# A change to a kernel

A Trainium2 kernel in raw Bass. Each change is traced through the code before it is run; then its result is given, and at the end why.

## The inputs

From the reference program:

~~~python
D_MODEL = 1024
BATCH = 1
SEQ = 256
DEPTH = 2
CTX_LEN = 256
GRID_W = 64
ROPE_BASE = 10000.0
NORM_EPS = 1e-6
LN_EPS = 1e-5
NEG_INF = -1e30
N_MOD = 9
FFN_RES = 0.5
D_FF = 2816
A_HEADS = 8
A_KV_HEADS = 2
A_HEAD_DIM = 64
A_WINDOW = 128
A_BLOCK = 128
B_CH = 512
B_KERNEL = 31
A_Q_W = A_HEADS * A_HEAD_DIM
A_KV_W = A_KV_HEADS * A_HEAD_DIM
AB_IN_W = A_Q_W + 2 * A_KV_W + 2 * B_CH
AB_OUT_W = A_Q_W + B_CH
C_HEADS = 8
C_Q_LORA = 256
C_KV_LORA = 256
C_NOPE = 128
C_ROPE = 64
C_V = 128
C_BLOCK = 128
kernel_name = "hybrid_prefix_dit_macaron_block"
_drawn_inputs = setup_inputs
def setup_inputs(seed: int = 0) -> dict:
    key = jax.random.key(seed)
    ks = jax.random.split(key, 32)
    f32 = jnp.float32
    n_even = (DEPTH + 1) // 2
    n_odd = DEPTH // 2
    def w(k, shape, fan_in, gain=1.0):
        return jax.random.normal(k, shape, f32) * (gain * fan_in ** -0.5)
    def ones_noise(k, shape):
        return 1.0 + 0.02 * jax.random.normal(k, shape, f32)
    def small(k, shape):
        return 0.02 * jax.random.normal(k, shape, f32)
    return {
        "x": jax.random.normal(ks[0], (BATCH, SEQ, D_MODEL), f32),
        "c": jax.random.normal(ks[1], (BATCH, D_MODEL), f32),
        "ctx": jax.random.normal(ks[2], (BATCH, CTX_LEN, D_MODEL), f32),
        "c_ctx": jax.random.normal(ks[3], (D_MODEL,), f32),
        "w_mod": w(ks[4], (DEPTH, D_MODEL, N_MOD * D_MODEL), D_MODEL, 0.5),
        "b_mod": small(ks[5], (DEPTH, N_MOD * D_MODEL)),
        "g_norm": ones_noise(ks[6], (DEPTH, 3, D_MODEL)),
        "ffn_w_in": w(ks[7], (DEPTH, 2, D_MODEL, 2 * D_FF), D_MODEL),
        "ffn_w_out": w(ks[8], (DEPTH, 2, D_FF, D_MODEL), D_FF),
        "ab_w_in": w(ks[9], (n_even, D_MODEL, AB_IN_W), D_MODEL),
        "a_sink": 0.5 * jax.random.normal(ks[10], (n_even, A_HEADS), f32),
        "b_w_dw": w(ks[11], (n_even, B_KERNEL, B_CH), B_KERNEL),
        "b_b_dw": small(ks[12], (n_even, B_CH)),
        "b_ln_g": ones_noise(ks[13], (n_even, B_CH)),
        "b_ln_b": small(ks[14], (n_even, B_CH)),
        "ab_w_out": w(ks[15], (n_even, AB_OUT_W, D_MODEL), AB_OUT_W),
        "c_w_dq": w(ks[16], (n_odd, D_MODEL, C_Q_LORA), D_MODEL),
        "c_g_q": ones_noise(ks[17], (n_odd, C_Q_LORA)),
        "c_w_uq": w(ks[18], (n_odd, C_Q_LORA, C_HEADS * (C_NOPE + C_ROPE)), C_Q_LORA),
        "c_w_dkv": w(ks[19], (n_odd, D_MODEL, C_KV_LORA + C_ROPE), D_MODEL),
        "c_g_kv": ones_noise(ks[20], (n_odd, C_KV_LORA)),
        "c_w_uk": w(ks[21], (n_odd, C_KV_LORA, C_HEADS * C_NOPE), C_KV_LORA),
        "c_w_uv": w(ks[22], (n_odd, C_KV_LORA, C_HEADS * C_V), C_KV_LORA),
        "c_w_o": w(ks[23], (n_odd, C_HEADS * C_V, D_MODEL), C_HEADS * C_V),
        "g_final": ones_noise(ks[24], (D_MODEL,)),
    }
def setup_inputs(seed=0):
    import zlib
    import numpy as np
    out = dict(_drawn_inputs(seed))
    spreads = {}
    factors = {'b_mod': 2.697,
     'g_norm': 8.0,
     'a_sink': 8.0,
     'b_b_dw': 28.725,
     'b_ln_g': 37.213,
     'b_ln_b': 41.964,
     'c_g_q': 8.0,
     'c_g_kv': 22.354,
     'g_final': 23.341}
    for name, (base, spread) in spreads.items():
        noise = np.random.default_rng([zlib.crc32(name.encode()), seed]).standard_normal(out[name].shape)
        drawn = base * np.exp(spread * noise) if base else spread * noise
        out[name] = __import__('jax').numpy.asarray(drawn.astype(out[name].dtype))
    for name, factor in factors.items():
        out[name] = (out[name] * factor).astype(out[name].dtype)
    return out
~~~

## The kernel

This version passes the check below. Parts that the changes do not touch are left out, as marked.

~~~python
from contextlib import ExitStack
import numpy as np
import concourse.bass as bass
from concourse import mybir
P = 128
D = 1024
DT = D // P
LAT, CTX = 256, 256
TOK = LAT + CTX
D_FF = 2816
GROUPS = (8, 8, 6)
SLAB = 2048
HALF = SLAB // 2
HEADS = 8
A_DIM, A_KV, B_CH, TAPS = 64, 2, 512, 31
CT = B_CH // P
# ... lines 17 to 23 left out
FFN_SLABS = sum(g + 4 for g in GROUPS)
W_FFN0 = 0
W_AB = W_FFN0 + FFN_SLABS
W_FFN1 = W_AB + 7 + 4
# ... lines 28 to 42 left out
CALL = {n: i for i, n in enumerate(NORMS)}
NORM_BASE = {}
_n = 0
for _name in NORMS:
    NORM_BASE[_name] = _n
    _n += NORM_TILES.get(_name, DT)
# ... lines 49 to 51 left out
V_LNG = V_BDW + CT
V_LNB = V_LNG + CT
V_GQ = V_LNB + CT
# ... lines 55 to 57 left out
N_VEC = V_WDW + CT * TAPS
C_ID, C_MASK, C_COS, C_SIN = 0, P, 3 * P, 3 * P + LAT
N_CONST = C_SIN + LAT
def build(nc, tokens, cond, cond_cols, vecs, consts, wmod, wstream, out):
# ... lines 62 to 64 left out
    with ExitStack() as ctx:
# ... lines 66 to 70 left out
        a_hi = sb("a_hi", [P, DT, TOK], F32R)
        a_lo = sb("a_lo", [P, DT, TOK], F32R)
        h_hi = sb("h_hi", [P, 8, TOK], F32R)
        h_lo = sb("h_lo", [P, 8, TOK], F32R)
# ... lines 75 to 78 left out
        work = sb("work", [P, 4, TOK])
# ... lines 80 to 109 left out
        with ExitStack() as first:
            mring = sb("mring", [P, 4, D], where=first)
            cb = sb("cb", [P, 2, D], where=first)
            unread = sb("unread", [P, D], mybir.dt.bfloat16, where=first)
            ypad = sb("ypad", [P, CT, 2, LAT + 2 * PAD], where=first)
        q_hi = sb("q_hi", [P, 7, TOK], F32R)
        q_lo = sb("q_lo", [P, 7, TOK], F32R)
        l_hi = sb("l_hi", [P, 3, TOK], F32R)
        l_lo = sb("l_lo", [P, 3, TOK], F32R)
        conv = spare[:].rearrange("p (c n) -> p c n", c=CT)
        ident = cst[:, C_ID:C_ID + P]
        cos, sin = cst[:, C_COS:C_COS + LAT], cst[:, C_SIN:C_SIN + LAT]
# ... lines 122 to 127 stand in the diff
        OUTB = 4
        S_BANK, PT_BANK, O_BANK, LN_BANK, NORM_BANK = (1, 4, 5), (6, 7), (0, 3), 2, 6
        in_tok = sem("in_tok")
        in_cond = sem("in_cond")
        in_rows = sem("in_rows")
        in_small = sem("in_small")
        raw_loaded = [sem(f"raw_loaded{i}") for i in range(2)]
        hi_ready = sem("hi_ready")
        lo_ready = sem("lo_ready")
        lo2_ready = sem("lo2_ready")
        both_split = sem("both_split")
        slab_done = sem("slab_done")
# ... lines 140 to 164 left out
        glu_done = sem("glu_done")
# ... lines 166 to 169 left out
        step_done = sem("step_done")
# ... lines 171 to 173 left out
        piece_lo = sem("piece_lo")
# ... lines 175 to 183 left out
        v_copy = sem("v_copy")
        ot_hi = sem("ot_hi")
        ot_lo = sem("ot_lo")
        ln_sum = sem("ln_sum")
        ln_mean = sem("ln_mean")
        ln_cent = sem("ln_cent")
        stat_sq = sem("stat_sq")
        stat_add = sem("stat_add")
        stat_ready = sem("stat_ready")
        lat_copy = sem("lat_copy")
        y_ready = sem("y_ready")
        stored = sem("stored")
# ... lines 196 to 204 stand in the diff
            return (1, n + 1) if n < TAPS - 1 else (3, n - (TAPS - 1) + OWN_TAPS)
        def tap_slot(n):
# ... lines 207 to 218 stand in the diff
        MLA_SIGNAL, n_step = [], 2
        for i in range(len(MLA_STEPS)):
            ends = {1: W_MLA + 3, 3: W_MLA + 4, 7: W_MLA + 5, 11: W_MLA + 6}.get(i)
            if ends is None:
                n_step += 1
                MLA_SIGNAL.append((step_done, n_step))
            else:
                MLA_SIGNAL.append((slab_done, ends))
        MLA_PIECES, MLA_PIECES_BY = [], []
        for i, parts in enumerate(MLA_STEPS):
            for t, (kind, n) in enumerate(parts):
                bank = ps[2 * (i % 2) + t]
                if kind == "kr":
                    piece = (bank, *cols(q_hi, q_lo, 6), ((0, LAT),), MLA_SIGNAL[i])
                elif kind == "q":
                    piece = (bank, *cols(q_hi, q_lo, n), ((0, LAT), (LAT, TOK)) if n >= 4 else (), MLA_SIGNAL[i])
                elif kind == "kn":
                    piece = (bank, *cols(a_hi, a_lo, n), (), MLA_SIGNAL[i])
                else:
                    piece = (bank, *cols(h_hi, h_lo, n), (), MLA_SIGNAL[i])
                MLA_PIECES.append(piece)
            MLA_PIECES_BY.append(len(AB_PIECES) + len(MLA_PIECES))
        N_AB = len(AB_PIECES)
        ROPE_INDEX = {}
        CTX_INDEX = {}
        for j, p in enumerate(AB_PIECES + MLA_PIECES):
# ... lines 245 to 248 left out
        def units(order):
            found, at = [], 0
            for h, qts in order:
                found.append((h, qts, at))
# ... lines 253 to 260 left out
        def spans(qts):
            n = TOK // len(qts)
            return [(qt, key0, i * n, n) for i, (qt, key0) in enumerate(qts)]
# ... lines 264 to 277 left out
        def _(sp):
            def slab(w, slot, wait=None):
                if wait is not None:
                    sp.wait_ge(lo_ready, wait)
                sp.dma_start(raw[:, slot], wstream[ds(w, 1)].rearrange("a p n -> p (a n)")) \
                  .then_inc(raw_loaded[slot], 16)
            def mod_tile(n, slot, wait=None):
                if wait is not None:
                    sp.wait_ge(mod_dots, wait)
                sp.dma_start(mring[:, slot], wmod[ds(n, 1)].rearrange("a p n -> p (a n)")) \
                  .then_inc(mod_loaded[slot], 16)
# ... lines 289 to 349 left out
        def _(pool):
            pool.memset(ones[:], 1.0).then_inc(gp_const, 1)
            pool.memset(ypad[:], 0.0).then_inc(gp_const, 1)
            def split_lo(w, slot, width=SLAB):
                pool.wait_ge(hi_ready, w + 1)
                pool.tensor_tensor(w_lo[:, slot, 0:width], raw[:, slot, 0:width],
                                   w_hi[:, slot, 0:width].bitcast(F32), ALU.subtract).then_inc(lo_ready, 1)
# ... lines 357 to 371 left out
            loop(0, W_AB + 2)
            for c in range(7):
                split_lo(W_AB + 2 + c, (W_AB + c) % 2)
                add_taps(ADDS_AFTER[c], ADDS_AFTER[c + 1])
            add_taps(ADDS_AFTER[7], CONV_ADDS)
            loop(W_AB + 9, W_FFN3)
            with pool.Fori(W_FFN3, N_SLABS - 1, 2) as w:
                for j in range(2):
                    split_lo(w + j, (W_FFN3 + j) % 2, HALF)
# ... lines 381 to 384 left out
        def _(act):
            def split_hi(w, slot, base, i=None):
                value = 16 * (base // 2 + 1)
                act.wait_ge(raw_loaded[slot], value if i is None else i * 16 + value)
                act.activation(w_hi[:, slot], raw[:, slot], ACT.Copy).then_inc(hi_ready, 1)
# ... lines 390 to 402 left out
            def modulated(name, s, nt):
                streams = nt // LAT
                def emit(k):
                    for dst, those in ((full[:, k % 2], 1), (a_hi[:, k], streams)):
# ... lines 407 to 412 left out
            def ffn(s, name, nt, next_norm, after_norm=None):
# ... lines 414 to 417 left out
                for g, size in enumerate(GROUPS):
                    with act.Fori(0, size - 1, 2) as i:
                        for j in range(2):
                            act.wait_ge(slab_done, i + (w + j + 1))
                            act.wait_ge(raw_loaded[(w + j) % 2], i * 8 + 16 * ((w + j + 2) // 2 + 1))
                            act.activation(w_hi[:, (w + j) % 2], raw[:, (w + j) % 2],
                                           ACT.Copy).then_inc(hi_ready, 1)
# ... lines 425 to 427 left out
                            act.activation(h_hi[:, ds(i + j, 1), 0:nt].rearrange("p a n -> p (a n)"),
                                           prod[:, (f + j) % 2, 0:nt], ACT.Copy).then_inc(hhi_ready, 1)
                    w, f = w + size, f + size
                    last = g == len(GROUPS) - 1
                    def out_step(j, i=None, split=True):
# ... lines 433 to 436 left out
                        if split:
                            act.wait_ge(slab_done, k(w + j + 1))
                            value = 16 * ((w + j + 2) // 2 + 1)
                            act.wait_ge(raw_loaded[(w + j) % 2], value if i is None else i * 8 + value)
                            act.activation(w_hi[:, (w + j) % 2], raw[:, (w + j) % 2],
                                           ACT.Copy).then_inc(hi_ready, 1)
# ... lines 443 to 453 left out
            def pieces(j, piece, base_wait=None):
                src, hi, _, runs, (s, value) = piece
                act.wait_ge(s, value)
                if runs:
                    r = ROPE_INDEX[j]
                    if len(runs) == 1:
                        if j >= 2:
                            act.wait_ge(piece_lo, j - 1)
                        act.activation(full[:, r % 2, LAT:TOK], src[:, LAT:TOK], ACT.Copy).then_inc(rope_ctx, 1)
                    act.wait_ge(rope_full, r + 1)
                    act.activation(hi, full[:, r % 2], ACT.Copy).then_inc(piece_hi, 1)
                else:
                    act.activation(hi, src[:], ACT.Copy).then_inc(piece_hi, 1)
            def attention(units, u0, sink, factor, pt_hi_buf, out_to, beside=None):
                for i in range(len(units) + 5):
                    if i < len(units):
# ... lines 470 to 474 left out
                        for n, (_, _, c0, width) in enumerate(spans(qts)):
# ... lines 476 to 484 left out
                    if 2 <= i < len(units) + 2:
# ... lines 486 to 489 left out
                        act.activation(pt_unit(pt_hi_buf, e, units[e][1]), pt_bank(e, units[e][1]),
                                       ACT.Copy).then_inc(pt_hi, 1)
                    if i >= 6 and i % 2 == 0:
                        p = (i - 6) // 2
                        act.wait_ge(pv_done, u0 // 2 + p + 1)
                        for rows, c, dst in out_to(a_hi, p):
                            last = act.activation(dst, ps[O_BANK[p % 2]][rows, c], ACT.Copy)
                        last.then_inc(ot_hi, 1)
            def mixer_out(w, b, nt, next_norm):
                for j in range(4):
# ... lines 500 to 502 left out
                    act.wait_ge(slab_done, w + j + 1)
                    split_hi(w + j + 2, (w + j) % 2, w + j + 2)
# ... lines 505 to 511 left out
            act.activation(ident_r[:], ident, ACT.Copy).then_inc(act_const, 1)
            act.activation(mask_r[:], cst[:, C_MASK:C_MASK + 2 * P].rearrange("p (a n) -> p a n", a=2),
                           ACT.Copy).then_inc(act_const, 1)
            split_hi(0, 0, 0)
            split_hi(1, 1, 1)
# ... lines 517 to 520 left out
            def tap_products(first, last):
                for n in range(first, last):
                    c, tap = add_tap(n)
                    if n >= 3:
                        act.wait_ge(tap_add, n - 2)
                    act.activation(tap_slot(n).rearrange("p (v n) -> p v n", v=2), ypad[:, c, :, tap:tap + LAT],
                                   ACT.Copy, scale=vec[:, V_WDW + c * TAPS + tap:V_WDW + c * TAPS + tap + 1]) \
                       .then_inc(tap_prod, 1)
            w = W_AB
            for c in range(CT):
                act.wait_ge(slab_done, w + c + 1)
                split_hi(w + c + 2, (w + c) % 2, w + c + 2)
                if c >= 2:
                    act.wait_ge(glu_done, c - 1)
                act.activation(sil[:, c % 2], ps[2 * (c % 2) + 1][:], ACT.Sigmoid).then_inc(glu_sig, 1)
                if c == 1:
                    act.wait_ge(glu_done, c + 1)
                    act.wait_ge(normed, NORM_BASE["ab"] + DT)
                    act.activation(conv[:, c].rearrange("p (v n) -> p v n", v=2), ypad[:, c, :, 0:LAT], ACT.Identity,
# ... lines 540 to 558 stand in the diff
                if i in (LN_UNIT + 3, LN_UNIT + 4):
                    for c in (0, 1) if i == LN_UNIT + 3 else (2, 3):
                        act.wait_ge(ln_cent, c + 1)
                        if c >= 2:
                            act.wait_ge(stat_add, 1)
                        act.activation(sq[:, c % 2], conv[:, c], ACT.Square).then_inc(stat_sq, 1)
            attention(AB_UNITS, 0, True, A_DIM ** -0.5, AB_PT[0], ab_out, ab_beside)
            def ln_emit(k):
                for dst in (full[:, k % 2], a_hi[:, 4 + k]):
                    last = act.activation(dst, xn[:, k % 2], ACT.Silu, bias=vec[:, V_LNB + k:V_LNB + k + 1],
                                          scale=vec[:, V_LNG + k:V_LNG + k + 1])
                last.then_inc(nhi_ready, 1)
            norm_apply("ln", CT, ln_emit)
            mixer_out(W_AB + 7, B_AB, TOK, "ffn1")
# ... lines 573 to 576 left out
            for i, nt in ((0, LAT), (1, TOK)):
                act.wait_ge(slab_done, w + i + 1)
                for t in range(2):
                    dst = spare[:, t * LAT:(t + 1) * LAT] if i == 0 else spare[:, (1 + t) * TOK:(2 + t) * TOK]
                    act.activation(dst, ps[2 * i + t][:, 0:nt], ACT.Copy).then_inc(lat_copy, 1)
# ... lines 582 to 584 left out
                split_hi(w + i + 2, (w + i) % 2, w + i + 2)
            def lora_emit(g, nt, dst):
                def emit(k):
                    gcol = vec[:, g + k:g + k + 1]
                    act.activation(full[:, k % 2, 0:nt], xn[:, k % 2, 0:nt], ACT.Copy, scale=gcol)
                    act.activation(dst(k), xn[:, k % 2, 0:nt], ACT.Copy, scale=gcol).then_inc(nhi_ready, 1)
# ... lines 591 to 594 left out
            j = N_AB
            for i, parts in enumerate(MLA_STEPS):
                for _ in parts:
                    pieces(j, MLA_PIECES[j - N_AB])
                    j += 1
                if MLA_SIGNAL[i][0] is slab_done:
                    x = MLA_SIGNAL[i][1] - 1
                    split_hi(x + 2, x % 2, x + 2)
# ... lines 603 to 606 left out
            for k in range(DT):
                act.wait_ge(xn_ready, base + k + 1)
                act.activation(spare[:, k * LAT:(k + 1) * LAT], xn[:, k % 2, 0:LAT], ACT.Copy,
                               scale=vec[:, V_GF + k:V_GF + k + 1]).then_inc(y_ready, 1)
        @block.vector
        def _(dve):
# ... lines 613 to 617 left out
            def mod_dot(slot, value, n):
                dve.wait_ge(mod_loaded[slot], value)
                dve.wait_ge(mod_first, n + 1)
                dve.tensor_tensor_reduce(unread[:], mring[:, slot], cb[:, 0], 1.0, 0.0,
                                         ALU.mult, ALU.add, stage[:, 0, slot:slot + 1]).then_inc(mod_first, 1)
                dve.tensor_tensor_reduce(mring[:, slot], mring[:, slot], cb[:, 1], 1.0, 0.0, ALU.mult, ALU.add,
                                         stage[:, 1, slot:slot + 1]).then_inc(mod_dots, 1)
# ... lines 625 to 655 left out
            def rsqrt(name, bank, nt, inv_n, eps):
# ... lines 657 to 669 left out
                dve.tensor_tensor(diag[:, 0:c], ident.unsqueeze(1).to_broadcast([P, c, P]),
                                  ry[:, 0:c].unsqueeze(2).to_broadcast([P, c, P]), ALU.mult).then_inc(diag_ready, 1)
            def norm_apply(name, bank, tiles, nt, src, dst_hi, dst_lo, context=None):
                base = NORM_BASE[name]
                dve.wait_ge(rstd_bc, CALL[name] + 1)
                for k in range(tiles + 1):
# ... lines 676 to 678 left out
                    if k >= 1:
# ... lines 680 to 684 left out
                        dve.tensor_tensor(dst_lo(e), full[:, e % 2, 0:nt], dst_hi(e).bitcast(F32),
                                          ALU.subtract).then_inc(normed, 1)
                    if context is not None and k < tiles:
# ... lines 688 to 690 left out
                        dve.tensor_scalar(full[:, k % 2, LAT:TOK], xn[:, k % 2, LAT:TOK], context[1](k),
                                          context[0](k), ALU.mult, ALU.add).then_inc(chain, 1)
            def residual_norm(name, nt, modulation=None):
# ... lines 694 to 697 left out
                norm_apply(name, NORM_BANK, DT, nt, lambda k: xT[:, k, 0:nt], lambda k: a_hi[:, k, 0:nt],
                           lambda k: a_lo[:, k, 0:nt],
                           [lambda k, x=x: x[:, s, 1, k:k + 1] for x in (shift, scale)] if nt == TOK else None)
            def out_tiles(s, b, w, j, nt, i=None):
                k = (lambda x: x) if i is None else (lambda x: i + x)
                for t in range(2):
                    dve.wait_ge(*((slab_done, k(w + j + 1)) if t else (tile0_done, k(b + j + 1))))
                    bank = ps[OUTB + 2 * ((b + j) % 2) + t]
                    m = 2 * j + t if i is None else i * 2 + (2 * j + t)
                    for v in range(nt // LAT):
# ... lines 708 to 712 left out
                        last = dve.scalar_tensor_tensor(out=x, in0=bank[:, c], scalar=g, in1=x,
                                                        op0=ALU.mult, op1=ALU.add)
                    last.then_inc(out_free[t], 1)
            def split_lo2(w, slot, i=None):
                dve.wait_ge(hi_ready, w + 1 if i is None else i + (w + 1))
                dve.tensor_tensor(w_lo[:, slot, HALF:SLAB], raw[:, slot, HALF:SLAB],
                                  w_hi[:, slot, HALF:SLAB].bitcast(F32), ALU.subtract).then_inc(lo2_ready, 1)
            def ffn(s, name, nt, next_norm, n0=0, modulation=None, finals=()):
# ... lines 721 to 727 left out
                for g, size in enumerate(GROUPS):
                    with dve.Fori(0, size - 1, 2) as i:
                        for j in range(2):
                            slot = (f + j) % 2
# ... lines 732 to 734 left out
                            dve.tensor_tensor(prod[:, slot, 0:nt], sil[:, slot, 0:nt], ps[2 * slot + 1][:, 0:nt],
# ... lines 736 to 739 left out
                            hi = h_hi[:, ds(i + j, 1), 0:nt].rearrange("p a n -> p (a n)").bitcast(F32)
                            lo = h_lo[:, ds(i + j, 1), 0:nt].rearrange("p a n -> p (a n)")
                            dve.tensor_tensor(lo, prod[:, slot, 0:nt], hi, ALU.subtract).then_inc(hid_ready, 1)
# ... lines 743 to 789 left out
            def pieces(j, piece):
                src, hi, lo, runs, (s, value) = piece
                dve.wait_ge(s, value)
                if runs:
                    r = ROPE_INDEX[j]
                    if len(runs) == 1:
                        dve.wait_ge(rope_ctx, CTX_INDEX[j] + 1)
                    for n, (c0, c1) in enumerate(runs):
                        ins = rotate(src[:, c0:c1], full[:, r % 2, c0:c1])
                        if n == len(runs) - 1:
                            ins.then_inc(rope_full, 1)
                        else:
                            link(ins)
                    whole = full[:, r % 2]
                else:
                    whole = src[:]
                dve.wait_ge(piece_hi, j + 1)
                dve.tensor_tensor(lo, whole, hi.bitcast(F32), ALU.subtract).then_inc(piece_lo, 1)
# ... lines 808 to 820 left out
            def attention(units, u0, sink, factor, pt_hi_buf, pt_lo_buf, out_to, beside=None):
                for i in range(len(units) + 6):
# ... lines 823 to 834 left out
                    if 1 <= i < len(units) + 1:
# ... lines 836 to 845 left out
                        for n in range(len(qts)):
                            last = dve.tensor_scalar(rdiag[:, e % 2, n], ident, rinv[:, at + n:at + n + 1], None,
# ... lines 848 to 857 left out
                    if i >= 7 and i % 2:
                        p = (i - 7) // 2
                        dve.wait_ge(ot_hi, u0 // 2 + p + 1)
                        for (rows, c, lo), (_, _, hi) in zip(out_to(a_lo, p), out_to(a_hi, p)):
                            last = dve.tensor_tensor(lo, ps[O_BANK[p % 2]][rows, c], hi.bitcast(F32), ALU.subtract)
# ... lines 863 to 879 left out
            def mod_to_rows(c):
                dve.wait_ge(mod_dots, DT * (c + 1))
                dve.tensor_copy(work[0:2, 2 * c], ps[2 * c][0:2, :])
                dve.tensor_copy(work[0:2, 2 * c + 1], ps[2 * c + 1][0:2, :]).then_inc(mod_rows, 1)
# ... lines 884 to 892 left out
                finalize(0, 0, ("shift", "scale"))
                link(dve.tensor_scalar(nsink[:], vec[:, V_SINK:V_SINK + HEADS], -1.0, None, ALU.mult))
            n0 = ffn(0, "ffn0", TOK, "ab", MOD_FIRST, first_modulation, ((0, 0, ("gate",)), (0, 1)))
            dve.wait_ge(mod_cols, n0)
            residual_norm("ab", TOK)
            finalize(0, 2)
            dve.wait_ge(gp_const, 2)
            for c in range(CT):
                dve.wait_ge(glu_sig, c + 1)
                dve.tensor_tensor(ypad[:, c, :, PAD:PAD + LAT], ps[2 * (c % 2)][:].rearrange("p (v n) -> p v n", v=2),
                                  sil[:, c % 2].rearrange("p (v n) -> p v n", v=2), ALU.mult).then_inc(glu_done, 1)
# ... lines 904 to 916 stand in the diff
                    link(dve.tensor_tensor(ss[:, 0], conv[:, 0], conv[:, 1], ALU.add))
                    link(dve.tensor_tensor(ss[:, 1], conv[:, 2], conv[:, 3], ALU.add))
                    dve.tensor_tensor(ss[:, 0], ss[:, 0], ss[:, 1], ALU.add).then_inc(ln_sum, 1)
                if i in (LN_UNIT + 2, LN_UNIT + 3):
                    dve.wait_ge(ln_mean, 1)
                    for c in (0, 1) if i == LN_UNIT + 2 else (2, 3):
                        dve.scalar_tensor_tensor(out=conv[:, c], in0=ps[LN_BANK][:], scalar=-1.0 / B_CH,
                                                 in1=conv[:, c], op0=ALU.mult, op1=ALU.add).then_inc(ln_cent, 1)
                if i == LN_UNIT + 4:
                    dve.wait_ge(stat_sq, 2)
                    dve.tensor_tensor(ss[:, 0], sq[:, 0], sq[:, 1], ALU.add).then_inc(stat_add, 1)
                if i == LN_UNIT + 5:
                    dve.wait_ge(stat_sq, 4)
                    link(dve.tensor_tensor(ss[:, 1], sq[:, 0], sq[:, 1], ALU.add))
                    dve.wait_ge(stat_add, 1)
                    dve.tensor_tensor(ss[:, 0], ss[:, 0], ss[:, 1], ALU.add).then_inc(stat_add, 1)
                if i == LN_UNIT + 6:
                    rsqrt("ln", LN_BANK, TOK, 1.0 / B_CH, LN_EPS)
            attention(AB_UNITS, 0, True, A_DIM ** -0.5, *AB_PT, ab_out, ab_beside)
            norm_apply("ln", LN_BANK, CT, TOK, lambda k: conv[:, k], lambda k: a_hi[:, 4 + k], lambda k: a_lo[:, 4 + k])
            mixer_out(1, W_AB + 7, B_AB, TOK, "ffn1")
# ... lines 938 to 943 left out
            for i, nt in ((0, LAT), (1, TOK)):
                dve.wait_ge(stat_sq, CT + 2 * i + 2)
# ... lines 946 to 954 left out
            for j in range(len(MLA_PIECES)):
                pieces(N_AB + j, MLA_PIECES[j])
# ... lines 957 to 967 left out
        def _(pe):
            def passes(dst, lhs_hi, lhs_lo, rhs_hi, rhs_lo, start, stop):
                pe.matmul(dst, lhs_lo, rhs_hi, start=start, stop=False, skip_group_check=True)
                pe.matmul(dst, lhs_hi, rhs_lo, start=False, stop=False, skip_group_check=True)
                return pe.matmul(dst, lhs_hi, rhs_hi, start=False, stop=stop, skip_group_check=True)
            def weights(slot, c0, n=P):
                return w_hi[:, slot, c0:c0 + n], w_lo[:, slot, c0:c0 + n]
            def two_tiles(slot, banks, nt, name=None):
                for k in range(DT):
                    if name is not None:
                        pe.wait_ge(normed, NORM_BASE[name] + k + 1)
                    for t in range(2):
                        last = passes(ps[banks[t]][:, 0:nt], *weights(slot, t * HALF + k * P),
                                      a_hi[:, k, 0:nt], a_lo[:, k, 0:nt], k == 0, k == DT - 1)
                return last
# ... lines 983 to 998 left out
            def out_slab(b, slot, j, kt, hi, lo, nt, w, i=None, waits=None):
                k0 = (lambda x: x) if i is None else (lambda x: i + x)
                pe.wait_ge(lo_ready, k0(w + j + 1))
                if w >= W_FFN3:
                    pe.wait_ge(lo2_ready, k0(w + j + 1 - W_FFN3))
                for t in range(2):
                    pe.wait_ge(out_free[t], k0(b + j + 1))
                    for k in range(kt):
                        if waits is not None and t == 0:
                            waits(k)
                        last = passes(ps[OUTB + 2 * ((b + j) % 2) + t][:, 0:nt],
                                      *weights(slot, (t * kt + k) * P), hi[:, k, 0:nt], lo[:, k, 0:nt],
                                      k == 0, k == kt - 1)
                    last.then_inc(slab_done if t else tile0_done, 1)
            def ffn(s, name, nt):
# ... lines 1014 to 1016 left out
                for g, size in enumerate(GROUPS):
                    with pe.Fori(0, size - 1, 2) as i:
                        for j in range(2):
                            pe.wait_ge(lo_ready, i + (w + j + 1))
# ... lines 1021 to 1024 left out
                            two_tiles((w + j) % 2, (2 * p, 2 * p + 1), nt,
                                      name if g == 0 and j == 0 else None).then_inc(slab_done, 1)
# ... lines 1027 to 1030 left out
                    with pe.Fori(0, 3, 2) as i:
                        for j in range(2):
                            out_slab(b, (w + j) % 2, j, size, h_hi, h_lo, nt, w, i, hidden if j == 0 else None)
                    w, b = w + 4, b + 4
            def attention(units, u0, chunks, mask, v, pt_buf, beside=None):
                for i in range(len(units) + 5):
                    if i < len(units):
# ... lines 1038 to 1041 left out
                        for qt, key0, c0, width in spans(qts):
                            parts = chunks(h, qt, key0)
                            for n, part in enumerate(parts):
                                last = passes(bank[:, c0:c0 + width], *part, n == 0, n == len(parts) - 1)
# ... lines 1046 to 1052 left out
                    if i >= 5 and i % 2:
# ... lines 1054 to 1060 left out
                        for k in range(tiles):
                            at = [x[p % 2].rearrange("p a n -> p (a n)")[:, 2 * k * n:2 * (k + 1) * n]
                                  for x in pt_buf]
                            last = passes(ps[O_BANK[p % 2]][:, 0:2 * n], *v(h, qts[0][1] // P + k), *at,
# ... lines 1065 to 1081 left out
            def turn_modulation(c):
# ... lines 1083 to 1085 left out
                for m in range(DT):
                    last = pe.transpose(ps[OUTB + c][:, 2 * m:2 * m + 2],
                                        work[0:2, 2 * c + m // 4, (m % 4) * P:(m % 4 + 1) * P], ident[0:2, 0:2])
# ... lines 1089 to 1094 left out
                    last = pe.matmul(ps[2 * c + m][0:2, :], ccol[:, k], mring[:, n % 4, m * 512:(m + 1) * 512],
                                     start=k == 0, stop=k == DT - 1)
                last.then_inc(mod_dots, 1)
                if n == MOD_FIRST - 5:
                    pe.wait_ge(ss_sum[1], 5)
                    token_colsum(NORM_BANK, ss[:, 0], TOK)
                if n == MOD_FIRST - 2:
                    token_spread("ffn0", NORM_BANK, TOK)
                if n in (DT + 2, MOD_FIRST - 1):
                    turn_modulation(0 if n < MOD_FIRST - 1 else 1)
            pe.wait_ge(act_const, 2)
# ... lines 1106 to 1131 stand in the diff
                return [(*q, h_hi[r, 4, k0:TOK], h_lo[r, 4, k0:TOK])]
# ... lines 1133 to 1138 stand in the diff
                if i == LN_UNIT + 6:
                    pe.wait_ge(stat_add, 2)
                    token_colsum(LN_BANK, ss[:, 0], TOK)
            attention(AB_UNITS, 0, ab_chunks, True, ab_v, AB_PT, ab_beside)
            token_spread("ln", LN_BANK, TOK)
            def mixer_out(b, w, nt, inputs):
                for j in range(4):
                    out_slab(b, (w + j) % 2, j, DT, a_hi, a_lo, nt, w, None, inputs if j == 0 else None)
            def ab_inputs(k):
                if k < 4:
                    pe.wait_ge(ot_lo, 3 * (k + 1))
                else:
                    pe.wait_ge(normed, NORM_BASE["ln"] + k - 3)
            mixer_out(B_AB, W_AB + 7, TOK, ab_inputs)
# ... lines 1153 to 1156 left out
            pe.wait_ge(lo_ready, w + 1)
            two_tiles(w % 2, (0, 1), LAT, "mla").then_inc(slab_done, 1)
            pe.wait_ge(lo_ready, w + 2)
            two_tiles((w + 1) % 2, (2, 3), TOK).then_inc(slab_done, 1)
            pe.wait_ge(lo_ready, w + 3)
            pe.wait_ge(stat_ready, 1)
            pe.wait_ge(lat_copy, 2)
            slot = (w + 2) % 2
            for k in range(DT):
                last = passes(ps[0][:], *weights(slot, k * P), a_hi[:, k], a_lo[:, k], k == 0, k == DT - 1)
            last.then_inc(step_done, 1)
# ... lines 1168 to 1172 left out
            def queries(i, slot, c0):
                for t in range(4):
                    for k in range(2):
                        c = k * LAT
                        last = passes(ps[2 * (i % 2) + t // 2][:, (t % 2) * LAT:(t % 2 + 1) * LAT],
                                      *weights(slot, c0 + (2 * t + k) * P), l_hi[:, 0, c:c + LAT],
                                      l_lo[:, 0, c:c + LAT], k == 0, k == 1)
                return last
            def step(i, emit):
                if i >= 2:
                    pe.wait_ge(piece_lo, MLA_PIECES_BY[i - 2])
                emit().then_inc(MLA_SIGNAL[i][0], 1)
            step(1, lambda: queries(1, slot, HALF))
            pe.wait_ge(lo_ready, w + 4)
            step(2, lambda: queries(2, (w + 3) % 2, 0))
            step(3, lambda: queries(3, (w + 3) % 2, HALF))
            pe.wait_ge(normed, NORM_BASE["ckv"] + 2)
            pe.wait_ge(lo_ready, w + 5)
            def nope_keys(i):
                def emit():
                    for t in range(2):
                        m = 2 * (i - 4) + t
                        for k in range(2):
                            last = passes(ps[2 * (i % 2) + t][:], *weights((w + 4) % 2, (2 * m + k) * P),
# ... lines 1197 to 1199 left out
            def values(i):
                def emit():
                    kt = i - 8
                    for t in range(2):
                        for k in range(2):
                            last = passes(ps[2 * (i % 2) + t][:], l_hi[:, 1 + k, kt * P:(kt + 1) * P],
                                          l_lo[:, 1 + k, kt * P:(kt + 1) * P],
                                          *weights((w + 5) % 2, k * D + t * 512, 512), k == 0, k == 1)
# ... lines 1208 to 1211 left out
            pe.wait_ge(lo_ready, w + 6)
            for i in range(8, 12):
                step(i, values(i))
            pe.wait_ge(piece_lo, N_AB + len(MLA_PIECES))
            def mla_chunks(h, qt, k0):
# ... lines 1217 to 1220 left out
                return [(q_hi[:, n, c:c + P], q_lo[:, n, c:c + P], a_hi[:, h], a_lo[:, h]),
                        (q_hi[r, rn, rc:rc + P], q_lo[r, rn, rc:rc + P], q_hi[r, 6], q_lo[r, 6])]
            def mla_v(h, kt):
                n, c = 2 * kt + h // 4, (h % 4) * C_V
                return h_hi[:, n, c:c + C_V], h_lo[:, n, c:c + C_V]
# ... lines 1226 to 1232 left out
def _ffn_slabs(w_in, w_out):
    n = D_FF // P
    gate_up = _tiles(w_in, DT, P).reshape(2, n, P, HALF)
    w_out = _tiles(w_out, n, P)
    slabs, at = [], 0
    for size in GROUPS:
        slabs.append(gate_up[:, at:at + size].transpose(1, 2, 0, 3).reshape(size, P, SLAB))
        part = w_out[:, :, at:at + size].reshape(4, 2, P, size * P).transpose(0, 2, 1, 3).reshape(4, P, 2 * size * P)
        if part.shape[2] < SLAB:
            part = np.concatenate([part, np.zeros((4, P, SLAB - part.shape[2]), part.dtype)], axis=2)
        slabs.append(part)
        at += size
    return slabs
def _pairs(w, rows):
    t = _tiles(w, rows, P)
    return t.reshape(t.shape[0] // 2, 2, P, rows * P).transpose(0, 2, 1, 3).reshape(-1, P, 2 * rows * P)
def _stream(ffn_w_in, ffn_w_out, ab_w_in, ab_w_out, c_w_dq, c_w_uq, c_w_dkv, c_w_uk, c_w_uv, c_w_o):
    aq, akv = HEADS * A_DIM, A_KV * A_DIM
    wq = ab_w_in[:, :aq].reshape(D, 2, 4, A_DIM).transpose(0, 2, 1, 3).reshape(D, aq)
    ab_w_out = np.concatenate([ab_w_out[:aq].reshape(2, 4, A_DIM, D).transpose(1, 0, 2, 3).reshape(aq, D),
# ... lines 1253 to 1259 stand in the diff
    kr = np.concatenate([c_w_dkv[:, LORA:], c_w_dkv[:, LORA:]], axis=1)
    kr = _tiles(kr, DT, P).reshape(P, HALF)
    mla = [_pairs(c_w_dq, DT), _pairs(c_w_dkv[:, :LORA], DT),
           np.concatenate([kr, uq[:, :HALF]], axis=1)[None], uq[:, HALF:][None],
           _tiles(c_w_uk, 2, P).transpose(1, 0, 2, 3).reshape(1, P, SLAB),
           c_w_uv.reshape(2, P, D).transpose(1, 0, 2).reshape(1, P, SLAB),
           _pairs(c_w_o, DT)]
    slabs = (_ffn_slabs(ffn_w_in[0, 0], ffn_w_out[0, 0]) + [_pairs(wab, DT), _pairs(ab_w_out, DT)]
             + _ffn_slabs(ffn_w_in[0, 1], ffn_w_out[0, 1]) + _ffn_slabs(ffn_w_in[1, 0], ffn_w_out[1, 0])
             + mla + _ffn_slabs(ffn_w_in[1, 1], ffn_w_out[1, 1]))
    return np.concatenate(slabs, axis=0)
def _columns(a):
    return a.reshape(-1, P).T
def _constants():
    q, k = np.arange(P)[:, None], np.arange(P)[None, :]
    mask0 = np.where(k <= q, 0.0, NEG)
    mask1 = np.where(q <= k, 0.0, NEG)
    t = np.arange(LAT)
    half = ROPE // 2
    inv = (np.float32(10000.0) ** (-np.arange(0, half, 2, dtype=np.float32) / np.float32(half))).astype(np.float32)
    row = (t // GRID_W).astype(np.float32)[:, None] * inv
    col = (t % GRID_W).astype(np.float32)[:, None] * inv
    ang = np.concatenate([row, row, col, col], axis=1).astype(np.float32)
    sign = np.tile(np.concatenate([-np.ones(half // 2), np.ones(half // 2)]), 2)
    cos, sin = np.cos(ang).T, (np.sin(ang) * sign).T
    c = np.concatenate([np.eye(P), mask0, mask1, np.tile(cos, (2, 1)), np.tile(sin, (2, 1))], axis=1)
    return np.ascontiguousarray(c, dtype=np.float32)
def kernel(x, c, ctx, c_ctx, w_mod, b_mod, g_norm, ffn_w_in, ffn_w_out, ab_w_in, a_sink, b_w_dw, b_b_dw,
# ... lines 1288 to 1290 left out
    (x, c, ctx, c_ctx, w_mod, b_mod, g_norm, ffn_w_in, ffn_w_out, ab_w_in, a_sink, b_w_dw, b_b_dw, b_ln_g, b_ln_b,
     ab_w_out, c_w_dq, c_g_q, c_w_uq, c_w_dkv, c_g_kv, c_w_uk, c_w_uv, c_w_o, g_final) = (
        np.asarray(a) for a in (x, c, ctx, c_ctx, w_mod, b_mod, g_norm, ffn_w_in, ffn_w_out, ab_w_in, a_sink, b_w_dw,
                                b_b_dw, b_ln_g, b_ln_b, ab_w_out, c_w_dq, c_g_q, c_w_uq, c_w_dkv, c_g_kv, c_w_uk,
                                c_w_uv, c_w_o, g_final))
    tokens = np.concatenate([x[0], ctx[0]], axis=0).T.reshape(DT, P, TOK).transpose(1, 0, 2)
    taps = b_w_dw[0].reshape(TAPS, CT, P).transpose(2, 1, 0).reshape(P, CT * TAPS)
    vecs = np.concatenate([_columns(g_norm), _columns(b_mod), _columns(g_final), _columns(b_b_dw), _columns(b_ln_g),
                           _columns(b_ln_b), _columns(c_g_q), _columns(c_g_kv),
                           np.broadcast_to(a_sink, (P, HEADS)), taps], axis=1)
    arrays = {
        "tokens": tokens,
        "cond": np.stack([c[0], c_ctx]),
        "cond_cols": np.stack([c[0], c_ctx]).reshape(2, DT, P).transpose(2, 1, 0),
        "vecs": vecs,
        "consts": _constants(),
        "wmod": np.concatenate([_tiles(w_mod[0][:, :MOD_FIRST * P], DT, D).transpose(0, 2, 1, 3).reshape(-1, P, D),
                                w_mod.transpose(0, 2, 1).reshape(2 * MODT, P, D)[MOD_FIRST:]], axis=0),
        "wstream": _stream(ffn_w_in, ffn_w_out, ab_w_in[0], ab_w_out[0], c_w_dq[0], c_w_uq[0], c_w_dkv[0], c_w_uk[0],
                           c_w_uv[0], c_w_o[0]),
    }
    arrays = {k: np.ascontiguousarray(a) for k, a in arrays.items()}
# ... lines 1313 to 1318 left out
    return np.ascontiguousarray(result.transpose(2, 1, 0).reshape(LAT, D))[None]
~~~

## The check

Each version is built for the chip and then run in the instruction-level simulator with its race detector on. The run must end, and the outputs must be finite and agree with the reference within bounds. A version can fail by a data race, a semaphore race, a deadlock, NaN or inf, wrong values, a read of memory that it has not written, or a refusal by the build. The simulator fills memory that was never written with NaN and refuses most reads of bytes that still belong to an earlier tile.

## Change 1, to the kernel above

~~~diff
--- before.py
+++ after.py
@@ -122,6 +122,7 @@
         xn, full = work[:, 0:2], work[:, 2:4]
         sil, prod = work[:, 0:2], work[:, 2:4]
         probs = work[:, 0:3]
+        v_rows = work[:, 0]
         AB_PT = [(x[:, 4:6], x[:, 6:8]) for x in (a_hi, a_lo)]
         MLA_PT = [(l_hi[:, 0:2], pt_hi1[:]), (l_lo[:, 0:2], pt_lo1[:])]
         ps = [ctx.enter_context(nc.psum_tensor(f"ps{i}", [P, 512], F32)) for i in range(8)]
@@ -196,9 +197,9 @@
         OWN_TAPS = 13
         CONV_OPS = 2 * TAPS + OWN_TAPS
         CONV_ADDS = 2 * TAPS - 1 - OWN_TAPS
-        ADDS_AFTER = (0, 0, 4, 8, 12, 16, 20, 24)
+        ADDS_AFTER = (0, 0, 4, 8, 12, 16, 24, 24)
         TAPS_AFTER = (0, 13, 26, 39, 52)
-        TAPS_PIECE = {1: 8, 3: 8, 4: 3, 5: 4}
+        TAPS_PIECE = (8, 0, 8, 7)
         def own_tap(n):
             return (0, 2, 3)[n // TAPS], n % TAPS
         def add_tap(n):
@@ -207,12 +208,13 @@
             return (ss[:, 0], ss[:, 1], diag[:].rearrange("p a n -> p (a n)"))[n % 3]
         def cols(hi, lo, i, a=0, b=TOK):
             return hi[:, i, a:b], lo[:, i, a:b]
-        AB_PIECES = []
-        for t in range(4):
-            AB_PIECES.append((ps[t % 2 + 2 * (t // 2 % 2)], *cols(h_hi, h_lo, t), ((0, LAT),),
-                              (slab_done, W_AB + 5 + t // 2)))
-        AB_PIECES.append((ps[0], *cols(h_hi, h_lo, 4), ((0, LAT),), (step_done, 1)))
-        AB_PIECES.append((ps[2], *cols(h_hi, h_lo, 5), (), (step_done, 2)))
+        AB_PIECES = [(ps[0], *cols(h_hi, h_lo, 4), ((0, LAT),), (step_done, 1))]
+        for t in range(2):
+            AB_PIECES.append((ps[2 + t], *cols(h_hi, h_lo, t), ((0, LAT),), (slab_done, W_AB + 6)))
+        AB_PIECES.append((ps[4], *cols(h_hi, h_lo, 5), (), (step_done, 2)))
+        for t in range(2):
+            AB_PIECES.append((ps[7 * t], *cols(h_hi, h_lo, 2 + t), ((0, LAT),), (slab_done, W_AB + 7)))
+        AB_EARLY = 4
         MLA_STEPS = [[("kr", 0)], [("q", 0), ("q", 1)], [("q", 2), ("q", 3)], [("q", 4), ("q", 5)]]
         MLA_STEPS += [[("kn", 2 * i), ("kn", 2 * i + 1)] for i in range(4)]
         MLA_STEPS += [[("v", 2 * i), ("v", 2 * i + 1)] for i in range(4)]
@@ -540,19 +542,26 @@
                                    bias=vec[:, V_BDW + c:V_BDW + c + 1],
                                    scale=vec[:, V_WDW + c * TAPS:V_WDW + c * TAPS + 1]).then_inc(tap_first, 1)
                 tap_products(ADDS_AFTER[c], ADDS_AFTER[c + 1])
-            for j in range(N_AB):
-                if j in (0, 2, 4):
-                    x = w + 4 + j // 2
-                    act.wait_ge(slab_done, x + 1)
-                    split_hi(x + 2, x % 2, x + 2)
-                if j == N_AB - 1:
+            for x in (w + 4, w + 5):
+                act.wait_ge(slab_done, x + 1)
+                split_hi(x + 2, x % 2, x + 2)
+                if x == w + 4:
+                    act.wait_ge(glu_done, 3)
+                    act.activation(v_rows, ps[1][:], ACT.Copy).then_inc(v_copy, 1)
+                    pieces(0, AB_PIECES[0])
+                    tap_products(ADDS_AFTER[4], ADDS_AFTER[5])
+                else:
+                    for j in range(1, AB_EARLY):
+                        pieces(j, AB_PIECES[j])
+                    tap_products(ADDS_AFTER[5], ADDS_AFTER[6])
+            def ab_beside(i):
+                if i == 0:
                     act.wait_ge(slab_done, w + 7)
-                    act.wait_ge(piece_lo, 4)
-                    act.activation(full[:, 1], ps[1][:], ACT.Copy).then_inc(v_copy, 1)
-                pieces(j, AB_PIECES[j])
-                if j in (1, 3, 5):
-                    tap_products(ADDS_AFTER[4 + j // 2], ADDS_AFTER[5 + j // 2])
-            def ab_beside(i):
+                    split_hi(w + 8, (w + 6) % 2, w + 8)
+                if i < 2:
+                    pieces(AB_EARLY + i, AB_PIECES[AB_EARLY + i])
+                if i == 1:
+                    act.wait_ge(piece_lo, N_AB)
                 n = ADDS_AFTER[7] + 2 * i
                 if n < CONV_ADDS:
                     tap_products(n, min(n + 2, CONV_ADDS))
@@ -904,13 +913,14 @@
                 dve.wait_ge(glu_done, c + 1)
                 conv_taps(TAPS_AFTER[c], TAPS_AFTER[c + 1])
             at = TAPS_AFTER[4]
-            for j in range(N_AB):
+            for j, taps in enumerate(TAPS_PIECE):
                 pieces(j, AB_PIECES[j])
-                taps = TAPS_PIECE.get(j, 0)
                 conv_taps(at, at + taps)
                 at += taps
             assert at == CONV_OPS
             def ab_beside(i):
+                if i < 2:
+                    pieces(AB_EARLY + i, AB_PIECES[AB_EARLY + i])
                 if i == LN_UNIT:
                     dve.wait_ge(conv_op, CONV_OPS)
                     dve.wait_ge(tap_add, CONV_ADDS)
@@ -1106,26 +1116,30 @@
             ffn(0, "ffn0", TOK)
             residual_norm("ab", TOK)
             w = W_AB
-            for c in range(6):
+            for c in range(CT):
                 pe.wait_ge(lo_ready, w + c + 1)
-                if 2 <= c < 6:
+                if c >= 2:
                     pe.wait_ge(glu_done, c - 1)
                 two_tiles((w + c) % 2, (2 * (c % 2), 2 * (c % 2) + 1), TOK,
                           "ab" if c == 0 else None).then_inc(slab_done, 1)
-            pe.wait_ge(lo_ready, w + 7)
-            pe.wait_ge(piece_lo, 2)
-            slot = (w + 6) % 2
-            for k in range(DT):
-                last = passes(ps[0][:], *weights(slot, k * P), a_hi[:, k], a_lo[:, k], k == 0, k == DT - 1)
-            last.then_inc(step_done, 1)
-            for k in range(DT):
-                last = passes(ps[1][:], *weights(slot, HALF + k * P), a_hi[:, k], a_lo[:, k], k == 0, k == DT - 1)
-            last.then_inc(slab_done, 1)
+            pe.wait_ge(lo_ready, w + 5)
+            pe.wait_ge(glu_done, 3)
+            for t in range(2):
+                for k in range(DT):
+                    last = passes(ps[t][:], *weights((w + 4) % 2, t * HALF + k * P), a_hi[:, k], a_lo[:, k],
+                                  k == 0, k == DT - 1)
+                last.then_inc(slab_done if t else step_done, 1)
+            pe.wait_ge(lo_ready, w + 6)
+            pe.wait_ge(glu_done, 4)
+            two_tiles((w + 5) % 2, (2, 3), TOK).then_inc(slab_done, 1)
             pe.wait_ge(v_copy, 1)
             for kt in range(4):
-                last = pe.transpose(ps[2][:, kt * P:(kt + 1) * P], full[:, 1, kt * P:(kt + 1) * P], ident)
+                last = pe.transpose(ps[4][:, kt * P:(kt + 1) * P], v_rows[:, kt * P:(kt + 1) * P], ident)
             last.then_inc(step_done, 1)
-            pe.wait_ge(piece_lo, N_AB)
+            pe.wait_ge(lo_ready, w + 7)
+            pe.wait_ge(piece_lo, 1)
+            two_tiles((w + 6) % 2, (0, 7), TOK).then_inc(slab_done, 1)
+            pe.wait_ge(piece_lo, AB_EARLY)
             def ab_chunks(h, qt, k0):
                 r = slice(A_DIM * (h // 4), A_DIM * (h // 4 + 1))
                 q = [x[r, h % 4, qt * P:(qt + 1) * P] for x in (h_hi, h_lo)]
@@ -1133,6 +1147,8 @@
             def ab_v(h, kt):
                 return h_hi[:, 5, kt * P:(kt + 1) * P], h_lo[:, 5, kt * P:(kt + 1) * P]
             def ab_beside(i):
+                if i == 3:
+                    pe.wait_ge(piece_lo, N_AB)
                 if i == LN_UNIT + 1:
                     pe.wait_ge(ln_sum, 1)
                     pe.matmul(ps[LN_BANK][:], ones[:], ss[:, 0], start=True, stop=True).then_inc(ln_mean, 1)
@@ -1253,7 +1269,7 @@
                                ab_w_out[aq:]], axis=0)
     wa, wg = ab_w_in[:, aq + 2 * akv:aq + 2 * akv + B_CH], ab_w_in[:, aq + 2 * akv + B_CH:]
     wconv = np.concatenate([wa.reshape(D, CT, 1, P), wg.reshape(D, CT, 1, P)], axis=2).reshape(D, 2 * B_CH)
-    wab = np.concatenate([wconv, wq, ab_w_in[:, aq:aq + 2 * akv]], axis=1)
+    wab = np.concatenate([wconv, ab_w_in[:, aq:aq + 2 * akv], wq], axis=1)
     uq = c_w_uq.reshape(LORA, HEADS, NOPE + ROPE)
     uq = np.concatenate([uq[:, :, :NOPE].reshape(LORA, -1), uq[:, :, NOPE:].reshape(LORA, -1)], axis=1)
     uq = _tiles(uq, 2, P).transpose(1, 0, 2, 3).reshape(P, 3 * HALF)
~~~

### Trace

1. Hunks in order.
 - `v_rows = work[:, 0]`: a new name for bytes that `sil[:, 0]`, `xn[:, 0]` and `probs[:, 0]` share.
 - `ADDS_AFTER` and `TAPS_PIECE`: the conv work is spread differently.
 - `AB_PIECES`: order becomes K, q0, q1, V, q2, q3, on banks 0, 2, 3, 4, 0, 7; `AB_EARLY = 4`.
 - ACT: V copy, K piece, q0, q1 and V pieces; `ab_beside` gains `split_hi(w + 8, ...)`, pieces 4 and 5 and two waits.
 - DVE: four pieces before attention, two in `ab_beside`.
 - PE: slab w+4 is K and V, w+5 is q0/q1, w+6 is q2/q3 on banks (0, 7); transposes go to `ps[4]`; waits `AB_EARLY`, then `N_AB` at i == 3.
 - Host: `wab` puts K and V before q.

2. Do host columns match the slabs? `wconv` is 1024 columns, four pair slabs. K and V take 128 each, so slab w+4 is K at t=0 and V at t=1. `wq` is 512 columns, slabs w+5 and w+6. PE writes K to `ps[0]`, V to `ps[1]`, q0/q1 to `ps[2]`/`ps[3]`, q2/q3 to `ps[0]`/`ps[7]`. Destinations are `h_hi` 4, 0, 1, 5, 2, 3, which `ab_chunks` (`h % 4`) and `ab_v` (tile 5) expect. The layout agrees.

3. Signal values. PE leaves `slab_done` at W_AB+4 after the four conv slabs. Slab w+4 gives `step_done` 1 on t=0 and `slab_done` W_AB+5 on t=1; slab w+5 gives W_AB+6; the transposes give `step_done` 2; slab w+6 gives W_AB+7. The pieces wait (step 1), (W_AB+6) twice, (step 2), (W_AB+7) twice. `n_step` starts at 2 for MLA, so the next value, 3, still fits. Only PE increments either semaphore.

4. Counts of conv work. `TAPS_PIECE` sums to 8+0+8+7 = 23; `TAPS_AFTER[4]` is 52; `CONV_OPS` is 62+13 = 75, so the assert holds. ACT products run 12..16, 16..24, then 24+2i up to `CONV_ADDS` = 48. Pool adds for c=4 are 12..16 after `split_lo(W_AB + 6)`, for c=5 16..24 after W_AB+7, for c=6 none, then 24..48. ACT issues `split_hi` w+6 before products 12..16, w+7 before 16..24 and w+8 before 24. Product n waits for n-2 adds, and each such add lies behind a split whose high half is already issued. No cycle appears.

5. PSUM reuse before attention. Slab w+4 overwrites banks 0 and 1, last used by c=2; `glu_done` 3 follows the sigmoid through `glu_sig`. Slab w+5 overwrites 2 and 3 after `glu_done` 4. Slab w+6 overwrites bank 0 after `piece_lo` 1, which follows both ACT's context copy and the DVE rotation of K. Banks 4 and 7 were last read for the first feed-forward; PE's `normed` waits come after the DVE residual work that drained them. Closed.

6. Is `v_rows` safe? `work[:, 0]` holds sigmoid c=2; ACT waits `glu_done` 3, so DVE has read it. ACT also waits `slab_done` w+5 before reading `ps[1]`. PE waits `v_copy` before the transposes. The next visible writer is the exponential of unit 0 through `probs`; ACT has by then passed piece 3's wait on `step_done` 2, fired by the last transpose. Closed by that wait. For `probs[:, 1]` the old reader was glu c=3, ordered because ACT waited `slab_done` w+6, behind PE's `glu_done` 4.

7. The `full` slots. Rope indices are r=0 (K), 1, 2 (q0, q1), 3, 4 (q2, q3), if the unprinted `ROPE_INDEX` loop counts in list order. Slots are 0, 1, 0, 1, 0. Piece 2 reuses slot 0 after `piece_lo` 1; piece 4 reuses slot 1 after `piece_lo` 3, covering piece 1; piece 5 reuses slot 0 after `piece_lo` 4, covering piece 2. Pieces 0 and 1 follow ACT's earlier wait on `normed` for "ab". Each write has its wait.

8. Does `probs` meet piece 5? `probs = work[:, 0:3]`, so its third slot is `full[:, 0]`, which piece 5 uses during i=1. If units rotate over three slots, unit 2 writes it at i=2. ACT runs `act.wait_ge(piece_lo, N_AB)` at i=1, after DVE's subtraction of piece 5. Units 0 and 1 take `work` 0 and 1, and piece 4's slot is `work` 3. No overlap.

9. Attention banks. Unit 0 scores into bank 1 after `v_copy`; unit 1 into bank 4 after `piece_lo` 4, the V piece; unit 2 into bank 5. `O_BANK` 0 is first used at i=5, behind PE's `N_AB` wait at i=3. Bank 7, `PT_BANK[1]`, serves unit 1. ACT copies unit `i - 2`, so PE writes bank 7 around i=3. The call of `beside` inside PE's loop is not printed. Even if it came late, unit 1's diagonal is produced by DVE at i=2, after DVE's piece 5 at i=1, and VectorE is strict FIFO as the Trainium skill's tensor-engine page states. Probably closed.

10. Are q tiles 2 and 3 read early? `ab_inputs` waits `ot_lo` 3*(k+1), three pairs of units per tile k, and tile k holds heads k and k+4. The first six units appear to use q tile 0, the next six tile 1. The wait at i=3 precedes any use of tiles 2 and 3.

11. Deadlock across engines at i=0 and 1. ACT's `ab_beside(0)` waits `slab_done` w+7, which PE issued before attention and which needs only `lo_ready` w+7 and `piece_lo` 1. DVE piece 4 waits on `rope_ctx` and `piece_hi`, ACT piece 4 on `rope_full`; they alternate. PE at i=3 needs both, but scores 0 and 1 are already issued. A cycle would arise only if ACT ran `beside` after its exponential while DVE ran it before its maximum; those lines are left out. The printed gaps allow both after the score work.

12. One more unseen place: the scratch of `rotate`. Running rotations inside attention would race only if that scratch were `work[:, 0:2]` or something attention uses. Its definition is left out and is not guessed at. The PT copies into `a_hi[:, 4:8]` come after PE's slab w+6 in PE order, which also covers `a_hi` as that slab's moving operand.

13. Weighing: no printed line gives a fault. The riskiest new access is `v_rows` on `work[:, 0]`, closed by `glu_done` 3 before and `step_done` 2 after; next is bank 7, closed by FIFO order and the i=3 wait. The remaining doubt is `rotate`'s scratch and the place of `beside`. The forecast is that the version should pass, with a data race as the likelier failure.

Verdict before the run: it passes the check (chance of passing: 75 in 100).

### Result

The version passed the check.

## Why change 1 passed

A near version deadlocked:

~~~text
DeadlockException: Deadlock detected!
simulate(): machine quiescent with 42 timeline(s) still parked — deadlock:
  core 0 I-1060: parked on SemWait { wait: SyncWait { sync_type: semaphore, id: 146, ant_name: Some("tap_add"), wait_mode: sem_ge_imm, wait_value: Some(21), wait_reg: None }, receive_overhead_ns: 8 }
  core 0 I-191: parked on SemWait { wait: SyncWait { sync_type: semaphore, id: 107, ant_name: Some("lo_ready"), wait_mode: sem_ge_imm, wait_value: Some(43), wait_reg: None }, receive_overhead_ns: 0 }
[cut]
~~~

From that version to this one:

~~~diff
--- before.py
+++ after.py
@@ -198,5 +198,5 @@
         CONV_OPS = 2 * TAPS + OWN_TAPS
         CONV_ADDS = 2 * TAPS - 1 - OWN_TAPS
-        ADDS_AFTER = (0, 0, 4, 8, 12, 16, 20, 24)
+        ADDS_AFTER = (0, 0, 4, 8, 12, 16, 24, 24)
         TAPS_AFTER = (0, 13, 26, 39, 52)
         TAPS_PIECE = (8, 0, 8, 7)
@@ -554,5 +554,5 @@
                     for j in range(1, AB_EARLY):
                         pieces(j, AB_PIECES[j])
-                    tap_products(ADDS_AFTER[5], ADDS_AFTER[7])
+                    tap_products(ADDS_AFTER[5], ADDS_AFTER[6])
             def ab_beside(i):
                 if i == 0:
~~~

The easiest place to break is the ring of ACT products and Pool adds. In `tap_products`, product n waits `tap_add` n-2, and Pool makes add n only after the `split_lo` before it, which waits `hi_ready` from ACT.

In this version `ADDS_AFTER` has 24 at index 6. Pool therefore does adds 16 to 23 straight after `split_lo` of W_AB+7, whose `split_hi` ACT issues at `x == w + 5`, ahead of `tap_products(ADDS_AFTER[5], ADDS_AFTER[6])`. Products 24 onward follow `split_hi(w + 8, ...)` in `ab_beside(0)`.

The near version ran the same products 16 to 23 before attention, but its table let Pool do only 16 to 19 after W_AB+7; adds 20 to 23 stood behind `split_lo` of W_AB+8. That needs `hi_ready` W_AB+9, from the `split_hi(w + 8, ...)` that ACT reaches later. Product 23 waits `tap_add` 21, that is add 20: the value in the message. W_AB is 34, so the parked `lo_ready` 43 is W_AB+9, the count that `split_lo` of W_AB+8 would have made and never did. The message does not name the engines; ACT for I-1060 is likely.

The old kernel kept 20 at index 6 safely because ACT issued that split at j = 4, before products 20 to 23 at j = 5. The rule comes from the code.

On a chip. No chip run of this version is shown, and a pass in the simulator leaves that open.

The trace in hindsight. Step 4 decided it: it paired products 16..24 with adds 16..24 after W_AB+7 and put `split_hi` w+8 before product 24. Recounted: 23 taps, total 75, adds ending at 48. 

Step 4 did not say that index 6 of `ADDS_AFTER` is the value holding the ring open.

Steps 8 to 11 lean on left-out attention lines (slot rotation, unit order, the place of `beside`), step 7 on the unprinted `ROPE_INDEX` loop, and step 12 on the unprinted `rotate`. The pass settles, for the simulator, the doubts over `rotate`'s scratch and the place of `beside`; it does not show those lines.

To carry over. When work on one in-order stream moves across a step that another engine's loop waits for, recount for each moved item which wait on the partner's side precedes it, and check that its producer is issued earlier on the first stream.
